# A change to a kernel

A Trainium2 kernel in raw Bass. Each change is traced through the code before it is run; then its result is given, and at the end why.

## The inputs

From the reference program:

~~~python
D_MODEL = 1024
BATCH = 1
SEQ = 1024
DEPTH = 2
DEC_BATCH = 8
DEC_SEQ = 4
PAST_LEN = 256
PAGE_SIZE = 128
N_A_LAYERS = DEPTH // 2
N_B_LAYERS = DEPTH - N_A_LAYERS
D_RNN = D_MODEL
N_RG_BLOCKS = 8
RG_BLOCK = D_RNN // N_RG_BLOCKS
RG_CONV_W = 4
RG_C = 8.0
HEAD_DIM = 64
N_HEADS = D_MODEL // (2 * HEAD_DIM)
D_K = N_HEADS * 2 * HEAD_DIM
D_V = N_HEADS * 2 * HEAD_DIM
ATTN_SCALE = HEAD_DIM ** -0.5
D_FF = 3 * D_MODEL
FFN_CONV_W = 3
N_BUCKETS = 32
MAX_DISTANCE = 128
Q_BLOCK = 128
EPS = 1e-6
NEG_INF = -1e30
kernel_name = 'yoco_rglru_diffattn_step'
~~~

The reference program's inputs, by name, type and shape:

~~~text
x_prompt: float32 [1, 1024, 1024]
x_sample: float32 [8, 4, 1024]
state_rglru_h: float32 [1, 8, 1024]
state_rglru_conv: float32 [1, 8, 3, 1024]
state_ffn_conv: float32 [2, 8, 2, 6144]
cache_k: float32 [20, 128, 8, 2, 64]
cache_v: float32 [20, 128, 8, 128]
page_table: int32 [8, 2]
rel_bias: float32 [32, 8]
norm_mix: float32 [2, 1024]
norm_ffn: float32 [2, 1024]
final_norm: float32 [1024]
rg_w_in: float32 [1, 1024, 2048]
rg_conv_w: float32 [1, 4, 1024]
rg_conv_b: float32 [1, 1024]
rg_w_a: float32 [1, 8, 128, 128]
rg_b_a: float32 [1, 1024]
rg_w_x: float32 [1, 8, 128, 128]
rg_b_x: float32 [1, 1024]
rg_lambda: float32 [1, 1024]
rg_w_out: float32 [1, 1024, 1024]
kv_norm: float32 [1024]
w_kv: float32 [1024, 2048]
attn_w_q: float32 [1, 1024, 1024]
lam_q1: float32 [1, 64]
lam_k1: float32 [1, 64]
lam_q2: float32 [1, 64]
lam_k2: float32 [1, 64]
attn_subln: float32 [1, 128]
attn_w_o: float32 [1, 1024, 1024]
ffn_w_up: float32 [2, 1024, 6144]
ffn_conv_w: float32 [2, 3, 6144]
ffn_conv_b: float32 [2, 6144]
ffn_w_down: float32 [2, 3072, 1024]
~~~

## The kernel

This version passes the check below. Parts that the changes do not touch are left out, as marked.

~~~python
from contextlib import ExitStack
import numpy as np
import concourse.bass as bass
from concourse import mybir
P = 128
D = 1024
KT = D // P
SEQ = 1024
NB, NS = 8, 4
TS = NB * NS
T = SEQ + TS
NCH = 3
CH = T // NCH
# ... lines 14 to 18 left out
HD = 64
DFF = 3072
FT = DFF // P
GROUPS = FT // 2
RW = 4
FW = 3
# ... lines 25 to 168 left out
C_RGB = C_RGW + RW * KT
# ... lines 170 to 179 left out
QUARTERS = 4
# ... lines 181 to 236 left out
BANK, TURN = places()
FINAL = 5 * KT
FLO = (0, 400, 800)
FW_ = (400, 400, 256)
def final_cols(c):
    return slice(FLO[c], FLO[c] + FW_[c])
def root_cols(c):
    return slice(FLO[c] // QUARTERS, (FLO[c] + FW_[c]) // QUARTERS)
# ... lines 245 to 248 left out
def program(nc, I, O, S):
# ... lines 250 to 252 left out
    with ExitStack() as ctx:
        top = [(nc.sbuf_base + 63) // 64 * 64]
        def at(name, shape, dt, offset):
            assert offset + 4 * int(np.prod(shape[1:])) <= nc.sbuf_usable_end, name
            return nc.alloc_sbuf_tensor_at(name, shape, dt, offset=offset)
# ... lines 258 to 275 left out
        ONES = sb("ones", [P, P])
        IDENT = sb("ident", [P, P])
        PICK = sb("first_rows", [P, P])
        EPSC = sb("eps", [P, 1])
        CARRY = sb("carriers", [P, 15])
        HBA = sb("half_b_a", [P, KT])
        HBX = sb("half_b_x", [P, KT])
        SP2 = sb("softplus_twice", [P, KT])
        SPM = sb("softplus_minus_4", [P, KT])
        SPT = sb("softplus_tmp", [P, 4, KT])
        NLAM = sb("neg_lambda", [P, 4])
        SUBG = sb("subln_scaled", [P, 1])
# ... lines 288 to 295 left out
        RINV = sb("inverse_rms", [P, T])
        l0 = top[0]
        LINEW = 1088
        Z = [sb(f"line{i}", [P, LINEW]) for i in range(7)]
        sb("behind_lines", [P, 192])
        c0 = top[0]
        XC1 = sb("xc1", [P, LINEW])
# ... lines 303 to 320 left out
        CONVT = at("conv_tmp", [P, LINEW], F32,
                   n0 - 4 * LINEW)
# ... lines 323 to 326 left out
        def region(lo, hi):
            o = [lo]
            def place(name, shape, dt=F32):
                t = at(name, shape, dt, o[0])
                o[0] += (4 * int(np.prod(shape[1:])) + 31) // 32 * 32
# ... lines 332 to 337 stand in the diff
        W2LO = [wr(f"last_w_lo{s}", [P, KT, P], F32R) for s in range(2)]
        er = region(l0 + 7 * 4 * LINEW, f0)
        tiles_at = [region(h1, n0)] * 6 + [region(l0, l0 + 2 * 4 * LINEW)] * 6 + [er] * 12
        SHI, SLO = {}, {}
        for n, (j, s, low) in enumerate((j, s, low) for s in (1, 2, 3) for j in range(4) for low in range(2)):
            (SLO if low else SHI)[s, j] = tiles_at[n](f"s{s}_{'lo' if low else 'hi'}{j}", [P, CH], F32R)
# ... lines 344 to 349 left out
        zr, cr, fr = region(l0, c0), region(c0, c1), region(g0, end)
        RT = at("roots_by_third", [P, CH], F32, l0 + 5 * 4 * LINEW)
        RQ = at("roots_by_quarter", [P, QT + TS], F32, l0 + 3 * 4 * LINEW)
        QHI, QLO, KHI, KLO = ([] for _ in range(4))
        for p, place in enumerate((xr, yr)):
            for name, hi, lo in (("q", QHI, QLO), ("k", KHI, KLO)):
                hi.append(place(f"{name}_high{p}", [P, SEQ], F32R))
                lo.append(place(f"{name}_low{p}", [P, SEQ], F32R))
        KC = xr("k_pages", [P, NB * NPG, PAGE])
        VC = xr("v_pages", [P, NB * NPG, P])
        KS = xr("k_sample", [P, TS])
# ... lines 361 to 373 left out
        SMK = cr("sample_mask", [P, TS + 2])
        OQ = fr("o_q", [P, 2, 8, P])
        OSM = fr("o_sample", [P, NH, TS])
        OSQ = fr("o_sample_sq", [P, NH, TS])
        SW = fr("sample_w_t", [P, NPG, TS])
        SWN = fr("sample_w_new_t", [P, TS])
        SOUT = fr("sample_out", [P, SBB, P])
        SC1 = fr("sample_c1", [P, NPG, TS])
        SCN = fr("sample_c1_new", [TS, TS])
# ... lines 383 to 387 left out
        PS = ctx.enter_context(nc.psum_tensor("psum", [P, 8, 512], F32))
# ... lines 389 to 396 left out
        sq_done, sum_done, sum_mm, root_done = (
            sem(n) for n in ("sq_done", "sum_done", "sum_mm", "root_done"))
# ... lines 399 to 405 left out
        line_mm, line_read, row_out, line_out = (
            sem(n) for n in ("line_mm", "line_read", "row_out", "line_out"))
# ... lines 408 to 411 left out
        FULL = dict(u_state=2 * FT, u_used=2 * FT, tap_done=2 * FT, vc_ready=FT, gc_ready=FT, gg_ready=FT, hf_ready=FT,
                    hh_ready=FT, hl_ready=FT, tail_out=16, op_hi=len(OP), op_lo=LOWS["op_lo"], dve_lo=LOWS["dve_lo"], mm=len(STEP),
# ... lines 414 to 421 left out
            def at(self, name, n):
                return FSEMS[name], n + self.l * FULL[name]
# ... lines 424 to 443 left out
        pick_set, quarter_ready, spread_mm, spread_read = (
            sem(n) for n in ("pick_set", "quarter_ready", "spread_mm", "spread_read"))
        third_ready, third_mm, third_read = (
            sem(n) for n in ("third_ready", "third_mm", "third_read"))
# ... lines 448 to 460 left out
        def as_acc(line):
            return line.rearrange("p (c t) -> p c t", c=NCH)
# ... lines 463 to 517 left out
                wait_half(eng, l, op)
        def first_third(line):
            return line[:, FW - 1:FW - 1 + CH]
        def h_hi(f):
# ... lines 522 to 527 stand in the diff
            eng.wait_ge(ev_done, EV[e] + 1)
        def wait_event_read(eng, *e):
            eng.wait_ge(ev_free[BANK[e]], TURN[e] + 1)
        def wait_weights_read(eng, g):
# ... lines 532 to 550 left out
        def _(sp):
# ... lines 552 to 554 left out
            def pairs(lo, hi):
                for u in range(lo, hi):
# ... lines 557 to 612 left out
            def sample_bias(h):
                for r in range(NS):
                    off = REL0 - PAST - r
                    sp.dma_start(SBI[r:P:NS, TS:SCOLS + NS],
# ... lines 617 to 671 left out
            for c, lo in ((c, lo) for c in range(NCH) for lo in range(0, KT, 2)):
# ... lines 673 to 675 left out
                sp.dma_start(O["y"][:, lo:hi, cols], X[:, lo:hi, cols]).then_inc(y_out, 16)
            sp.wait_ge(y_out, 16 * NCH * KT // 2)
# ... lines 678 to 682 left out
        def _(pool):
            pool.memset(ONES[:, :], 1.0).then_inc(pool_const, 1)
            pool.memset(EPSC[:, :], EPS).then_inc(pool_const, 1)
# ... lines 686 to 742 left out
            def split_scaled(n):
                u = U_A + n
                s = u % 2
                if n < 2:
                    pool.wait_ge(*FS[0].at("mm", max(SLOTS_END[2 * n:2 * n + 2])))
# ... lines 748 to 762 left out
            def low_qk(n):
                h, k = divmod(n, 3)
                hi, lo = ((QHI, QLO), (KHI, KLO))[k]
                pool.wait_ge(qkh_done, 2 * h + k + 1)
                pool.tensor_tensor(lo[h % 2][:, :], RAW[n % 2][:, 0:SEQ], hi[h % 2][:, :].bitcast(F32),
# ... lines 768 to 786 left out
        def _(pe):
            def product(s, k, a, hi, lo, start, stop, whi=WHI, wlo=WLO):
                for c in range(NCH):
                    for w, r, first, final in ((whi, hi, True, False), (wlo, hi, False, False),
                                               (whi, lo, False, True)):
# ... lines 792 to 795 left out
            def unit(u, a, lows=None, release=False):
                pe.wait_ge(w_lo, whole(u))
                wait_room(pe, a)
                if lows is None and not release:
                    s = u % 2
                    for c in range(NCH):
                        cols = slice(c * CH, (c + 1) * CH)
# ... lines 803 to 809 left out
                for k in range(KT):
                    if lows is not None:
                        pe.wait_ge(nlo_done, lows + k + 1)
                    last = product(u % 2, k, a, XNH[:, k, :], XNL[:, k, :], k == 0, k == KT - 1)
                    if release and k < KT - 1:
# ... lines 815 to 830 stand in the diff
                pe.wait_ge(dve_const, 1)
                for c in range(2):
                    last = pe.matmul(PS[0:NH, 6 + c, :], TAB[:, :], HOT[:, c * 512:(c + 1) * 512],
# ... lines 834 to 844 left out
            def first(j, ks):
                for k in ks:
                    for w, r in ((WHI, XNH), (WLO, XNH), (WHI, XNL)):
# ... lines 848 to 854 left out
                        for c in range(NCH):
# ... lines 856 to 867 left out
            norm_sum(0)
# ... lines 869 to 898 left out
            def ffn(l, norm, a_end):
                q = FS[l]
                def block(z, op, k, hi, lo, start):
# ... lines 902 to 904 left out
                    return pe.matmul(out, op_hi(op)[:, k, :], lo, start=False, stop=True, skip_group_check=True)
                def ready(op):
                    wait_low(pe, l, op)
                def straight(f, val):
                    if f:
                        pe.wait_ge(*q.at("k_read", 2 * f - 1 + val))
                    for k in range(KT):
# ... lines 912 to 915 left out
                        if k % 4 == 3:
                            last.then_inc(q["mm"], 1)
                def part(z, op, hi, lo, start):
                    ready(op)
                    for k in range(4):
                        last = block(z, op, k, hi[k], lo[k], start and k == 0)
                    last.then_inc(q["mm"], 1)
# ... lines 923 to 929 left out
                        pe.wait_ge(*q.at("s_lo", S_AT[3, s]))
                def pair(f):
                    a = up_banks(f)
# ... lines 933 to 939 stand in the diff
                            pe.wait_ge(*q.at("a_read", 2))
                        else:
                            pe.wait_ge(*q.at("x_read", outs_before(f)))
# ... lines 943 to 976 left out
                def first_pair():
                    wait_read(pe, a_end - 2)
                    def tiles(val, half, thirds):
                        op = (("b12", "b22") if val else ("b11", "b21"))[half], 0
                        ready(op)
                        for k in range(4 * half, 4 * half + 4):
                            if not val:
                                pe.wait_ge(*q.at("xl", k + 1))
                            for c in thirds:
                                cols = slice(c * CH, (c + 1) * CH)
                                last = block((2, 5, 7)[c] if val else (0, 1, 6)[c], op, k % 4, XNH[:, k, cols],
                                             XNL[:, k, cols], k == 0)
                        return last
# ... lines 990 to 999 stand in the diff
                        pe.wait_ge(*q.at(what, n))
                def down(g, outs, pair_before):
                    for o in outs:
# ... lines 1003 to 1017 left out
                        for c in range(NCH):
# ... lines 1019 to 1025 left out
                        last.then_inc(q["mm"], 1)
# ... lines 1027 to 1042 left out
            for k in range(KT):
                last = product((U_A + 1) % 2, k, A_A + 1, XNH[:, k, :], XNL[:, k, :], k == 0,
                               k == KT - 1)
                if k == 6:
                    pe.wait_ge(root_done, 4)
                    pe.wait_ge(sum_done, (KT - 1) * 3)
                    for c in range(NCH):
                        sums = pe.matmul(PS[32 * c:32 * (c + 1), 6, 0:CH], ONES[:, 0:32],
                                         Z[2][:, c * CH:(c + 1) * CH], start=True, stop=True)
                    sums.then_inc(sum_mm, 1)
# ... lines 1053 to 1059 stand in the diff
                    last = pe.matmul(PS[:, (6, 7, 2)[c], 0:CH], PICK[rows, :], RT[rows, :],
                                     start=True, stop=True)
                last.then_inc(third_mm, 1)
            pos = [0]
            def fill(n):
                for j in range(pos[0], min(pos[0] + n, PRODUCTS)):
                    q, k = divmod(j, KT)
                    m, c = divmod(q, NCH)
# ... lines 1068 to 1075 left out
                    s, cols = (U_A + m) % 2, slice(c * CH, (c + 1) * CH)
# ... lines 1077 to 1089 left out
            def scores(g):
# ... lines 1091 to 1101 left out
                for b in range(0, n, 512):
                    w = min(512, n - b)
                    for j, (q, k) in enumerate(((QHI, KHI), (QLO, KHI), (QHI, KLO))):
                        for c in range(2):
                            rows = slice(c * HD, (c + 1) * HD)
                            last = pe.matmul(PS[:, 2 + 2 * c + b // 512, 0:w],
                                             q[p][rows, i * P:(i + 1) * P], k[p][rows, b:b + w],
# ... lines 1109 to 1139 left out
            def sample_scores(h):
# ... lines 1141 to 1144 left out
                for bb in range(SBB):
                    for j in range(SG):
                        b = SG * bb + j
                        pe.matmul(PS[32 * j:32 * (j + 1), z, 0:TS], QP[:, 32 * b:32 * (b + 1)], KS[:, :],
                                  start=(bb == 0), stop=(bb == SBB - 1))
                for bb in range(SBB):
                    for j in range(SG):
                        b = SG * bb + j
                        last = pe.matmul(PS[32 * j:32 * (j + 1), z, TS:SCOLS],
# ... lines 1154 to 1157 left out
            def sample_weights(h):
                z = open_event("weights", h)
                pe.transpose(PS[0:TS, z, 3 * P:4 * P], RAW[(3 * h + 2) % 2][:, SEQ:T], IDENT[:, :])
                pe.wait_ge(spn_done, h + 1)
                pe.transpose(PS[0:TS, z, 0:P], SPR[:, 0:TS], IDENT[:, :])
                for g in range(NPG):
                    last = pe.transpose(PS[:, z, (g + 1) * P:(g + 2) * P],
                                        SPR[:, TS + g * P:TS + (g + 1) * P], IDENT[:, :])
# ... lines 1166 to 1191 left out
            def project(k, j, chunks):
# ... lines 1193 to 1195 left out
                for c in chunks:
                    cols = slice(c * CH, (c + 1) * CH)
# ... lines 1198 to 1203 left out
                                     start=False, stop=(k == KT - 1))
                if k == KT - 1:
                    last.then_inc(acc_done, 1)
# ... lines 1207 to 1213 stand in the diff
                if g >= 2:
                    turn_weights(g - 2)
                if g >= 3:
# ... lines 1217 to 1236 left out
            pe.matmul(PS[:, z, 0:NH * TS], ONES[:, :], OSQ[:, :, :].rearrange("p h t -> p (h t)"),
# ... lines 1238 to 1253 left out
            project(6, 0, range(NCH))
# ... lines 1255 to 1258 left out
            project(7, 0, range(NCH))
            for k in range(6, NH):
                project(k, 1, range(NCH))
# ... lines 1262 to 1292 left out
            def final_sums(c, z, line, first, end):
                n = FW_[c] // QUARTERS
                for j in range(QUARTERS):
                    lo = FLO[c] + n * j
                    last = pe.matmul(PS[32 * j:32 * (j + 1), z, 0:n], ONES[:, 0:32],
                                     line[:, lo:lo + n], start=first, stop=end)
                if end:
                    last.then_inc(fin_mm, 1)
            def final_spread(c, z):
                pe.wait_ge(fin_inv, c + 1)
                pe.wait_ge(picks_set, 1 + QUARTERS)
                n = FW_[c] // QUARTERS
                for j in range(QUARTERS):
# ... lines 1306 to 1308 left out
            pe.wait_ge(root_done, 8)
# ... lines 1310 to 1330 left out
        def _(act):
            step = Steps(act, act_step)
            def square(r, k):
                if k >= 2:
                    act.wait_ge(sum_done, (KT - 1) * r + max(1, k - 2))
                act.activation(squares(r, k), X[:, k, :], ACT.Square).then_inc(sq_done, 1)
            def high(gain, k):
# ... lines 1338 to 1344 stand in the diff
                act.activation(RINV[:, SEQ:T], PS[:, y, lo:lo + TS], ACT.Sqrt, bias=EPSC[:, :],
                               scale=1.0 / D).then_inc(root_done, 1)
            def norm_after_units(l, r, a0, gain, released):
                q = FS[l]
                def base(j):
                    act.activation(STMP[j][:, 0], X[:, j, CH:2 * CH], ACT.Copy, scale=col(gain + j)
                                   ).then_inc(q["s_base"], 1)
                def s_high(j, s):
                    act.wait_ge(*q.at("s_sum", 4 * j + s))
                    out = SHI[s, j] if s == 4 else SHI[s, j][:, :]
                    act.activation(out, STMP[j][:, s % 4], ACT.Copy).then_inc(q["s_hi"], 1)
                def row_high(k):
                    act.activation(XNH[:, k, :], X[:, k, :], ACT.Copy, scale=col(gain + k)).then_inc(q["xh"], 1)
# ... lines 1358 to 1376 left out
                row_high(KT - 1)
                act.activation(CARRY[:, 11 + 2 * l:12 + 2 * l], EPSC[:, :], ACT.Sqrt)
                for op in (("b12", 0), ("b22", 0)):
# ... lines 1380 to 1394 stand in the diff
                act.activation(op_hi(op) if out is None else out, op_src(op), ACT.Copy).then_inc(FS[l]["op_hi"], 1)
            def top(l, op):
                if l and op[:2] == ("d", GROUPS - 1):
                    act.wait_ge(*FS[l].at("mm", STEP["p4", FT - 1] + 1))
                    wait_src(act, l, op)
                    weights_top(l, op, last_hi(op[2]))
                else:
                    act.wait_ge(*FS[l].at("mm", SLOT[op][1]))
                    wait_src(act, l, op)
                    weights_top(l, op)
            def copied(l, f, step):
                act.wait_ge(*FS[l].at("mm", STEP[step, f] + 1))
                z = up_banks(f) + (step == "p5")
                to = {"p1": Z[2][:, 0:CH], "p5": Z[4][:, FW - 1 + CH:FW - 1 + 2 * CH], "p6": Z[4][:, FW - 1:FW - 1 + CH]}
                act.activation(to[step], PS[:, z, 0:CH], ACT.Copy).then_inc(FS[l]["copied"], 1)
            act.wait_ge(pool_const, 4)
            act.activation(CARRY[:, 10:11], EPSC[:, :], ACT.Copy)
            def raw(n):
                act.wait_ge(sum_done, KT - 1)
                wait_acc(act, acc_rec(n))
                act.activation(as_acc((Z[1], Z[3])[n][:, 0:T]), acc(acc_rec(n)), ACT.Copy
                               ).then_inc(acc_free[acc_rec(n) % 2], 1)
            def bias_line():
                act.wait_ge(line_mm, 1)
                act.activation(BLN[:, 0:SEQ].rearrange("h (c n) -> h c n", c=2), PS[0:NH, 6:8, :],
                               ACT.Copy, scale=-1.0).then_inc(line_read, 1)
                act.wait_ge(line_read, 1)
                act.wait_ge(dve_const, 3)
                act.dma_start(S["row"], BLN[:, :]).then_inc(row_out, 16)
            def weights_high(u):
# ... lines 1425 to 1430 left out
                act.activation(WHI[:, s], WRAW[:, s], ACT.Copy).then_inc(w_hi, 1)
# ... lines 1432 to 1439 left out
            act.activation(SPT[:, 1], SPT[:, 0], ACT.Exp, scale=-1.0).then_inc(act_const, 1)
            root(0)
# ... lines 1442 to 1447 left out
            def tap(n):
                act.wait_ge(rec_used, n + 1)
                act.activation(samples(Z[4], RW - 1)[:, :, 0:RW - 1], RST[:, n], ACT.Copy
# ... lines 1451 to 1457 left out
                act.activation(taps_line(n)[:, 0:m], Z[4][:, 0:m], ACT.Identity, scale=col(C_RGW + n),
                               bias=col(C_RGB + n)).then_inc(rec_tap, 1)
            def xc_high(n):
# ... lines 1461 to 1463 left out
                act.activation(XCH[:, :], XCS[n % 2][:, 0:T], ACT.Copy).then_inc(xch_ready, 1)
# ... lines 1465 to 1468 left out
            def tanh_a(n):
# ... lines 1470 to 1474 left out
                act.activation(as_acc(Z[6][:, 0:T]), acc(acc_diag(n)), ACT.Tanh, scale=0.5,
                               bias=HBA[:, n:n + 1]).then_inc(acc_free[acc_diag(n) % 2], 1)
            def tanh_x(n):
                wait_acc(act, acc_diag(n) + 1)
                act.wait_ge(h_done, n + 1)
                act.activation(as_acc(Z[1][:, 0:T]), acc(acc_diag(n) + 1), ACT.Tanh, scale=0.5,
                               bias=HBX[:, n:n + 1]).then_inc(acc_free[(acc_diag(n) + 1) % 2], 1)
            def decay(n):
                wait_read(act, acc_diag(n))
                act.activation(Z[2][:, 0:T], Z[6][:, 0:T], ACT.Tanh, scale=SP2[:, n:n + 1],
                               bias=SP2[:, n:n + 1]).then_inc(s_ready, 1)
                act.activation(Z[3][:, 0:T], Z[6][:, 0:T], ACT.Exp, scale=SPM[:, n:n + 1],
                               bias=SPM[:, n:n + 1]).then_inc(exp_ready, 1)
            def decay_root(n):
                act.wait_ge(s_ready, n + 1)
                act.activation(Z[2][:, 0:T], Z[2][:, 0:T], ACT.Sqrt).then_inc(sqrt_ready, 1)
# ... lines 1491 to 1493 left out
            def y_high(k):
                act.wait_ge(y_done, k + 1)
                act.wait_ge(xn_free, k + 1) if k < KT - 1 else wait_acc(act, acc_gate(KT - 1))
                act.activation(XNH[:, k, :], Y[:, k, :], ACT.Copy).then_inc(nhi_done, 1)
# ... lines 1498 to 1549 left out
            def ffn(l):
                q = FS[l]
                m = SEQ + NB * (FW - 1 + NS)
                def state(f, v):
                    if f:
                        act.wait_ge(*q.at("u_used", 2 * f - 1 + v))
                    act.activation(samples(Z[4 + v], FW - 1)[:, :, 0:FW - 1], FST[:, v * FT + f], ACT.Copy
                                   ).then_inc(q["u_state"], 1)
                def tap(f, v):
# ... lines 1559 to 1563 left out
                    act.activation((Z[6], Z[3])[v][:, 0:m], Z[4 + v][:, 0:m], ACT.Identity,
                                   scale=col(w), bias=col(w + FW * 2 * FT)).then_inc(q["tap_done"], 1)
# ... lines 1566 to 1568 left out
                def high_h(f):
                    act.wait_ge(*q.at("hf_ready", f + 1))
                    if f == FT - 1:
                        act.wait_ge(*q.at("mm", STEP["p4", f] + 1))
                    elif f >= 3:
                        act.wait_ge(*q.at("mm", STEP["d", (f - 3) // 2, KT - 1] + 1))
                    act.activation(h_hi(f), Z[2][:, 0:T], ACT.Copy).then_inc(q["hh_ready"], 1)
# ... lines 1576 to 1634 left out
            for k in range(KT):
                act.wait_ge(*FS[0].at("x_read", KT * (GROUPS - 1) + k + 1))
                act.activation(XNH[:, k, :], X[:, k, :], ACT.Copy).then_inc(nhi_done, 1)
            act.dma_start(S["x"], X[:, :, :]).then_inc(x_out, 16)
            for k in range(KT):
                square(2, k)
            wait_acc(act, A_A)
            act.activation(as_acc(RAW[0][:, :]), acc(A_A), ACT.Copy).then_inc(acc_free[A_A % 2], 1)
# ... lines 1643 to 1649 stand in the diff
                h, k = divmod(n, 3)
                wait_raw(act, n)
                if h >= 2:
# ... lines 1653 to 1655 left out
                act.activation((QHI, KHI)[k][h % 2][:, :], RAW[n % 2][:, 0:SEQ], ACT.Copy
                               ).then_inc(qkh_done, 1)
            def sample_queries(h):
# ... lines 1659 to 1662 left out
                for c in range(2):
                    q = slice(c * HD, (c + 1) * HD)
                    for bb in range(SBB):
                        o = bb * (P + NS) + 8 * c
                        new = RAW[3 * h % 2][q, SEQ + bb * SG * NS:SEQ + (bb + 1) * SG * NS]
                        last = act.activation(
                            QP[q, o:o + P].rearrange("p (j y) -> p j y", j=SG)[:, :, 0:NS],
                            new.rearrange("p (j s) -> p j s", j=SG), ACT.Copy)
                last.then_inc(qs_done, 1)
            def keys_out(h):
# ... lines 1673 to 1676 left out
                act.activation(KS[:, :], RAW[n % 2][:, SEQ:T], ACT.Copy).then_inc(ks_done, 1)
            def values_out(h):
# ... lines 1679 to 1681 left out
                for half in range(2):
                    wait_event(act, "v", h, half)
                    act.activation(V[h % 2][:, 4 * half:4 * half + 4, :].rearrange("p t e -> p (t e)"),
                                   PS[:, bank(("v", h, half)), :], ACT.Copy
                                   ).then_inc(ev_free[BANK["v", h, half]], 1)
            def weights_back(g):
# ... lines 1688 to 1690 left out
                for half in range(halves(g)):
                    e = ("w", g, half)
                    wait_event(act, *e)
                    lo, hi = 512 * half, min(n, 512 * half + 512)
                    act.activation(WTS[g % 2][:, lo:hi], PS[:, bank(e), 0:hi - lo], ACT.Copy
                                   ).then_inc(ev_free[BANK[e]], 1)
            def exponentials(g):
                h, i = g // 8, tile_of(g)
                for c in range(2):
                    act.wait_ge(ttr_done, 2 * g + c + 1)
                    pr = PR[c][g % (4 - 2 * c)][:, 0:(i + 1) * P]
                    act.activation(pr, pr, ACT.Exp, scale=-1.0, bias=MX[:, g % 4, c:c + 1],
# ... lines 1703 to 1710 left out
            def deviation(h):
                act.wait_ge(var_done, h + 1)
                act.activation(SM[:, 2], SM[:, 1], ACT.Sqrt, scale=1.0 / P).then_inc(std_done, 1)
            def output_back(h, half):
# ... lines 1715 to 1718 left out
                act.activation(OTB[half][:, :], PS[:, bank(e), :], ACT.Copy,
                               scale=SUBG[:, :]).then_inc(ev_free[BANK[e]], 1)
# ... lines 1721 to 1723 left out
            def output_high(h, half):
                e = ("ot", h, half)
                wait_event(act, *e)
                act.activation(XNH[:, h, 512 * half:512 * (half + 1)], PS[:, bank(e), :], ACT.Copy,
                               scale=SUBG[:, :]).then_inc(nhi_done if half else oth_done, 1)
            def sample_exponentials(h):
                wait_event_read(act, "scores", h)
                act.activation(SPR[:, :], SPR[:, :], ACT.Exp, scale=-1.0, bias=SST[:, 0:1],
                               accum_out=SST[:, 1:2]).then_inc(sexp_done, 1)
            def sample_second(h):
# ... lines 1734 to 1737 left out
                for g in range(NPG + 1):
                    rows = TS if g == 0 else P
                    out = SCN[:, :] if g == 0 else SC1[:, g - 1, :]
                    act.activation(out.rearrange("p (j r) -> p j r", j=SG),
                                   PS[0:rows, bank(e), g * P:(g + 1) * P].rearrange(
# ... lines 1743 to 1750 left out
            def sample_back(h):
# ... lines 1752 to 1755 left out
                act.activation(SOUT[:, :, :].rearrange("p b e -> p (b e)"), PS[:, bank(e), 0:SBB * P],
                               ACT.Copy).then_inc(ev_free[BANK[e]], 1)
# ... lines 1758 to 1807 left out
            act.activation(OSQ[:, :, :].rearrange("p h t -> p (h t)"),
                           PS[:, bank(("squares",)), 0:NH * TS], ACT.Sqrt,
                           scale=1.0 / P, bias=EPSC[:, :]).then_inc(ev_free[BANK["squares",]], 1)
            weights_back(STEPS - 1)
            act.wait_ge(son_done, 1)
            act.activation(XNH[:, :, SEQ:T], OSM[:, :, :], ACT.Copy, scale=SUBG[:, :]
# ... lines 1814 to 1830 left out
            def final_root(c, z):
                act.wait_ge(fin_mm, c + 1)
                act.activation(RQ[:, root_cols(c)], PS[:, z, 0:FW_[c] // QUARTERS], ACT.Sqrt,
                               bias=EPSC[:, :], scale=1.0 / D).then_inc(fin_root, 1)
            act.activation(CARRY[:, 9:10], EPSC[:, :], ACT.Sqrt)
            for c in range(NCH):
# ... lines 1837 to 1844 left out
        def _(dve):
            step = Steps(dve, dve_step)
            MUL, ADD, SUB = ALU.mult, ALU.add, ALU.subtract
            def conv_first(src, tmp, taps, bias, hist):
                n = SEQ + NB * (hist + NS)
                if bias is not None:
                    step(dve.tensor_scalar(tmp[:, 0:n], src[:, 0:n], taps[0], bias, MUL, ADD))
# ... lines 1852 to 1861 left out
            def evac_line(a, line, hist, i=None, m=0):
# ... lines 1863 to 1865 left out
                dve.tensor_tensor(line[:, hist:hist + c2].rearrange("p (c t) -> p c t", c=2),
                                  PS[:, b:b + 2, 0:CH],
                                  RINV[:, 0:c2].rearrange("p (c t) -> p c t", c=2), MUL)
                dve.tensor_tensor(line[:, hist + c2:hist + SEQ], PS[:, b + 2, 0:left],
                                  RINV[:, c2:SEQ], MUL)
                dve.tensor_tensor(samples(line, hist)[:, :, hist:hist + NS],
                                  PS[:, b + 2, left:CH].rearrange("p (b s) -> p b s", b=NB),
                                  RINV[:, SEQ:T].rearrange("p (b s) -> p b s", b=NB), MUL
                                  ).then_inc(acc_free[a % 2], 1)
            def evac(a, line, i=None, m=0):
                wait_acc(dve, a, i, m)
                dve.tensor_tensor(as_acc(line), acc(a), as_acc(RINV[:, :]), MUL
                                  ).then_inc(acc_free[a % 2], 1)
            def add_square(r, k):
                if k:
                    dve.wait_ge(sq_done, KT * r + k + 1)
                    if k > 1:
                        dve.wait_ge(sum_done, (KT - 1) * r + k - 1)
                    dve.tensor_tensor(Z[2][:, 0:T], squares(r, 0) if k == 1 else Z[2][:, 0:T],
                                      squares(r, k), ADD).then_inc(sum_done, 1)
            def low(m, gain, k):
# ... lines 1887 to 1892 stand in the diff
            def low_plain(done, k):
                dve.wait_ge(nhi_done, done + k + 1)
                dve.tensor_tensor(XNL[:, k, :], X[:, k, :], XNH[:, k, :].bitcast(F32), SUB
                                  ).then_inc(nlo_done, 1)
# ... lines 1897 to 1905 left out
            dve.memset(PICK[:, :], 0.0).then_inc(pick_set, 1)
            dve.wait_ge(pick_set, 1)
            for j in range(QUARTERS):
                dve.memset(PICK[32 * j:32 * j + 1, :], 1.0).then_inc(pick_set, 1)
# ... lines 1910 to 1931 left out
            step(dve.reciprocal(TT, TT))
# ... lines 1933 to 1935 left out
            inverse(0)
# ... lines 1937 to 1950 left out
            def scaled_line(n):
                src = (TI, A_)[n]
                wait_read(dve, acc_rec(n))
                dve.tensor_tensor(REC[:, RW - 1:RW - 1 + SEQ], src[:, 0:SEQ], RINV[:, 0:SEQ], MUL)
                dve.tensor_tensor(samples(REC, RW - 1)[:, :, RW - 1:RW - 1 + NS],
                                  src[:, SEQ:T].rearrange("p (b s) -> p b s", b=NB),
                                  RINV[:, SEQ:T].rearrange("p (b s) -> p b s", b=NB), MUL
# ... lines 1958 to 2102 left out
            def norm_after_units(l, r, a0, gain):
# ... lines 2104 to 2115 left out
                def s_low(j, s):
                    dve.wait_ge(*q.at("s_hi", S_AT[j, s]))
                    hi, lo = (SHI[s, j], SLO[s, j]) if s == 4 else (SHI[s, j][:, :], SLO[s, j][:, :])
                    dve.tensor_tensor(lo, STMP[j][:, s % 4], hi.bitcast(F32), SUB).then_inc(q["s_lo"], 1)
# ... lines 2120 to 2139 left out
                    row_low(k)
                add_to_x(a0 + KT - 1, KT - 1)
                for s in (1, 2, 3):
                    s_low(2, s)
# ... lines 2144 to 2149 stand in the diff
                if l == 0:
# ... lines 2151 to 2157 stand in the diff
                c, o = final_piece(n)
                x = X[:, o, final_cols(c)]
                dve.wait_ge(fin_done, n + 1)
                dve.tensor_tensor(x, PS[:, n % 6, 0:FW_[c]], x, ADD).then_inc(fin_read, 1)
            def x_add(l, g, o):
                dve.wait_ge(*FS[l].at("mm", STEP["d", g, o] + 1))
# ... lines 2164 to 2166 left out
            def ffn(l, s_low):
                q = FS[l]
                h0, left = FW - 1, SEQ - 2 * CH
                def plain_third(f, v):
                    line = Z[4 + v]
                    dve.wait_ge(*q.at("mm", STEP[("k1b" if v else "k2b") if f else ("g2" if v else "v2"), f] + 1))
# ... lines 2173 to 2175 left out
                    dve.tensor_tensor(line[:, h0 + 2 * CH:h0 + SEQ], PS[:, z, 0:left], RINV[:, 2 * CH:SEQ], MUL)
                    dve.tensor_tensor(samples(line, h0)[:, :, h0:h0 + NS],
                                      PS[:, z, left:CH].rearrange("p (b s) -> p b s", b=NB),
                                      RINV[:, SEQ:T].rearrange("p (b s) -> p b s", b=NB), MUL
                                      ).then_inc(q["k_read"], 1)
                def gate_first(f):
                    line = Z[5][:, h0:h0 + CH]
                    dve.wait_ge(*q.at("copied", copies(f, "p1")))
                    dve.wait_ge(*q.at("mm", STEP["p2", f] + 1))
# ... lines 2185 to 2187 left out
                    step(dve.tensor_tensor(line, line, RINV[:, 0:CH], MUL))
                def value_first(f):
                    line = Z[4][:, h0:h0 + CH]
                    dve.wait_ge(*q.at("copied", copies(f, "p6")))
                    dve.wait_ge(*q.at("mm", STEP["p3", f] + 1))
                    dve.tensor_tensor(line, line, PS[:, up_banks(f) + 1, 0:CH], ADD).then_inc(q["b_read"], 1)
                def value_second(f):
                    line = Z[4][:, h0 + CH:h0 + 2 * CH]
                    dve.wait_ge(*q.at("copied", copies(f, "p5")))
                    dve.wait_ge(*q.at("mm", STEP["p7", f] + 1))
                    dve.tensor_tensor(line, line, PS[:, up_banks(f), 0:CH], ADD).then_inc(q["a_read"], 1)
                def value_scaled(f):
# ... lines 2200 to 2202 left out
                    step(dve.tensor_tensor(both, both, RINV[:, 0:2 * CH], MUL))
                def gate_second(f):
                    dve.wait_ge(*q.at("mm", STEP["p4", f] + 1))
                    dve.tensor_tensor(Z[5][:, h0 + CH:h0 + 2 * CH], PS[:, up_banks(f), 0:CH], RINV[:, CH:2 * CH],
                                      MUL).then_inc(q["a_read"], 1)
                def first_thirds(v, banks, read):
                    dve.wait_ge(*q.at("mm", STEP["g2" if v else "v2", 0] + 1))
                    for c in range(2):
                        dve.tensor_tensor(Z[4 + v][:, h0 + c * CH:h0 + (c + 1) * CH], PS[:, banks[c], 0:CH],
                                          RINV[:, c * CH:(c + 1) * CH], MUL).then_inc(q[read[c]], 1)
# ... lines 2213 to 2322 left out
            dve.memset(VS[:, :], 0.0).then_inc(q_zero, 1)
            dve.memset(SWN[:, :], 0.0).then_inc(q_zero, 1)
            dve.wait_ge(mask_in, 16)
            step(dve.scalar_tensor_tensor(CROW[:, :], SMK[:, TS + 1:TS + 2], NLAM[:, 3:4],
# ... lines 2327 to 2335 stand in the diff
            evac(A_A + 1, RAW[1][:, :])
            def low_first(n):
                hi, lo = ((QHI, QLO), (KHI, KLO))[n]
                dve.wait_ge(qkh_done, n + 1)
                dve.tensor_tensor(lo[0][:, :], RAW[n][:, 0:SEQ], hi[0][:, :].bitcast(F32), SUB
# ... lines 2341 to 2354 left out
            def evac_chunks(upto):
                for q in range(taken[0], upto):
                    m, c = divmod(q, NCH)
                    n = m + 2
                    cols = slice(c * CH, (c + 1) * CH)
# ... lines 2360 to 2362 left out
                    if n % 3 == 0:
                        dve.scalar_tensor_tensor(RAW[n % 2][:, cols], PS[:, chunk_bank(q), 0:CH], -HD ** -0.5,
                                                 RINV[:, cols], MUL, MUL).then_inc(raw_done, 1)
                    else:
                        dve.tensor_tensor(RAW[n % 2][:, cols], PS[:, chunk_bank(q), 0:CH], RINV[:, cols], MUL
# ... lines 2368 to 2396 left out
            def combine(g):
# ... lines 2398 to 2402 left out
                step(dve.reciprocal(SM[:, 3, 0:1], SSUM[:, h % 2, 1, i:i + 1]))
# ... lines 2404 to 2415 left out
            def scaled(h):
                dve.wait_ge(std_done, h + 1)
                step(dve.reciprocal(SM[:, 2], SM[:, 2]))
# ... lines 2419 to 2421 left out
            def sample_biases(h):
                dve.wait_ge(sb_in, 16 * NS * (h + 1))
                dve.tensor_tensor(SBI[:, 0:TS].rearrange("p (b s) -> p b s", b=NB),
                                  SBI[:, SCOLS:SCOLS + NS].unsqueeze(1).to_broadcast([P, NB, NS]),
                                  SMK[:, 0:TS].rearrange("p (b s) -> p b s", b=NB), ADD
# ... lines 2427 to 2546 left out
            def final_inverse(c):
                dve.wait_ge(fin_root, c + 1)
                dve.reciprocal(RQ[:, root_cols(c)], RQ[:, root_cols(c)]).then_inc(fin_inv, 1)
# ... lines 2550 to 2622 left out
def kernel(x_prompt, x_sample, state_rglru_h, state_rglru_conv, state_ffn_conv, cache_k, cache_v,
# ... lines 2624 to 2668 left out
    I = {k: nc.dram_tensor(f"in_{k}", v.shape, dt.from_np(v.dtype), kind="ExternalInput").ap()
         for k, v in inputs.items()}
    O = {k: nc.dram_tensor(f"out_{k}", s, dt.float32, kind="ExternalOutput").ap()
         for k, s in _OUTPUTS.items()}
    S = {k: nc.dram_tensor(f"scratch_{k}", s, dt.float32, kind="Internal").ap()
         for k, s in {"x": (P, KT, T), "row": (NH, LINE), "line": (NH, P * LINE),
                       "o": (P, NH, SEQ)}.items()}
# ... lines 2676 to 2678 left out
    def rows(a):
# ... lines 2680 to 2690 left out
~~~

## The check

Each version is built for the chip and then run in the instruction-level simulator with its race detector on. The run must end, and the outputs must be finite and agree with the reference within bounds. A version can fail by a data race, a semaphore race, a deadlock, NaN or inf, wrong values, a read of memory that it has not written, or a refusal by the build. The simulator fills memory that was never written with NaN and refuses most reads of bytes that still belong to an earlier tile.

## Change 1, to the kernel above

~~~diff
--- before.py
+++ after.py
@@ -332,6 +332,7 @@
                 assert o[0] <= hi, name
                 return t
             return place
+        SROOT = at("roots_in_sum_line", [P, CH], F32, l0 + 2 * 4 * LINEW)
         PICKS = at("first_rows_apart", [P, QUARTERS, P], F32, l0 + 4 * 4 * LINEW)
         wr = region(n0, n1)
         W2HI = [wr(f"last_w_hi{s}", [P, KT, P], F32R) for s in range(2)]
@@ -522,6 +523,12 @@
             return XNH[:, KT - 1, :] if f == FT - 1 else HHI[:, f % 3, :]
         def h_lo(f):
             return XNL[:, KT - 1, :] if f == FT - 1 else HLO[:, f % 3, :]
+        def spreads(r):
+            return 3 if r == 1 else 7
+        def spread_pieces():
+            b = SEQ - 2 * CH >> 1
+            return [(0, PS[:, 3, 0:CH], 0, CH), (1, PS[:, 4, 0:CH], 0, CH), (2, PS[:, 3, CH:CH + b], 0, b),
+                    (2, PS[:, 4, CH:CH + b], b, b), (2, PS[:, 0, CH:CH + TS], 2 * b, TS)]
         def squares(r, k):
             return Z[(3, 6)[k % 2] if r % 2 else k % 2][:, 0:T]
         def wait_event(eng, *e):
@@ -815,16 +822,32 @@
                         last.then_inc(xn_free, 1)
                 last.then_inc(acc_done, 1)
             def norm_sum(r):
-                z, y, lo = (6, 2, CH) if r == 0 else (3, 5, CH)
-                if r:
-                    pe.wait_ge(root_done, 2 * r)
-                if r == 1:
-                    pe.wait_ge(line_read, 1)
+                z, y, lo = 6, 2, CH
                 pe.wait_ge(sum_done, (KT - 1) * (r + 1))
                 pe.matmul(PS[:, z, :], ONES[:, :], Z[2][:, 0:512], start=True, stop=True)
                 pe.matmul(PS[:, z + 1, :], ONES[:, :], Z[2][:, 512:SEQ], start=True, stop=True)
                 pe.matmul(PS[:, y, lo:lo + TS], ONES[:, :], Z[2][:, SEQ:T], start=True, stop=True
                           ).then_inc(sum_mm, 1)
+            def norm_thirds(r):
+                pe.wait_ge(root_done, 2 * r)
+                if r == 1:
+                    pe.wait_ge(line_read, 1)
+                pe.wait_ge(sum_done, (KT - 1) * (r + 1))
+                for c in range(NCH):
+                    last = pe.matmul(PS[32 * c:32 * (c + 1), 3, 0:CH], ONES[:, 0:32],
+                                     Z[2][:, c * CH:(c + 1) * CH], start=True, stop=True)
+                last.then_inc(sum_mm, 1)
+            def norm_spread(r):
+                pe.wait_ge(pick_set, 1 + QUARTERS)
+                pe.wait_ge(third_ready, r)
+                for i, (c, out, lo, n) in enumerate(spread_pieces()):
+                    if i == 2:
+                        pe.wait_ge(third_mm, spreads(r) - 1)
+                    rows = slice(32 * c, 32 * (c + 1))
+                    last = pe.matmul(out, PICK[rows, :], SROOT[rows, lo:lo + n], start=True, stop=True)
+                    if i < 2:
+                        last.then_inc(third_mm, 1)
+                last.then_inc(third_mm, 1)
             def bias_line():
                 pe.wait_ge(root_done, 2)
                 pe.wait_ge(tab_in, 32)
@@ -933,7 +956,7 @@
                     b, c = a + 1, a + 2
                     def p1():
                         if f == 1:
-                            pe.wait_ge(root_done, 2 * norm + 2)
+                            pe.wait_ge(third_read, 2 * norm)
                         elif half_down(f - 1):
                             pe.wait_ge(*q.at("x_read", outs_before(f) - 1))
                         elif f == 2:
@@ -990,10 +1013,9 @@
                     tiles(0, 0, range(NCH)).then_inc(q["mm"], 1)
                     tiles(0, 1, range(NCH)).then_inc(q["mm"], 1)
                     wait_read(pe, a_end - 1)
-                    norm_sum(norm)
-                    tiles(1, 0, (0, 2))
-                    pe.wait_ge(root_done, 2 * norm + 2)
-                    tiles(1, 0, (1,)).then_inc(q["mm"], 1)
+                    norm_thirds(norm)
+                    tiles(1, 0, range(NCH)).then_inc(q["mm"], 1)
+                    norm_spread(norm)
                     tiles(1, 1, range(NCH)).then_inc(q["mm"], 1)
                 def free_of_pair(f):
                     for what, n in (("a_read", 2 * f + 2), ("b_read", f + 1), ("c_read", f + 1)):
@@ -1053,7 +1075,7 @@
             last.then_inc(acc_done, 1)
             def spread_roots():
                 pe.wait_ge(pick_set, 1 + QUARTERS)
-                pe.wait_ge(third_ready, 1)
+                pe.wait_ge(third_ready, 2)
                 wait_read(pe, A_A)
                 for c in range(NCH):
                     rows = slice(32 * c, 32 * (c + 1))
@@ -1207,7 +1229,7 @@
             fill(KT)
             spread_roots()
             fill(LEAD - KT)
-            pe.wait_ge(third_read, 2)
+            pe.wait_ge(third_read, 4)
             for g in range(STEPS):
                 h, t = divmod(g, 8)
                 scores(g)
@@ -1338,7 +1360,12 @@
                 act.activation(XNH[:, k, :], X[:, k, :], ACT.Copy, scale=col(gain + k)
                                ).then_inc(nhi_done, 1)
             def root(r):
-                z, y, lo = (6, 2, CH) if r == 0 else (3, 5, CH)
+                if r:
+                    act.wait_ge(sum_mm, r + 1)
+                    act.activation(SROOT[0:32 * NCH, :], PS[0:32 * NCH, 3, 0:CH], ACT.Sqrt,
+                                   bias=EPSC[0:32 * NCH, :], scale=1.0 / D).then_inc(root_done, 2)
+                    return
+                z, y, lo = 6, 2, CH
                 act.wait_ge(sum_mm, r + 1)
                 act.activation(RINV[:, 0:SEQ].rearrange("p (b t) -> p b t", b=2), PS[:, z:z + 2, :],
                                ACT.Sqrt, bias=EPSC[:, :], scale=1.0 / D).then_inc(root_done, 1)
@@ -1380,15 +1407,19 @@
                     act.wait_ge(acc_done, a0 + KT)
                     wait_src(act, l, op)
                     weights_top(l, op)
+                root(r)
                 for s in (2, 1, 3):
                     s_high(3, s)
                 top(l, ("b11", 1))
                 top(l, ("b21", 1))
-                root(r)
                 act.activation(CARRY[:, 12 + 2 * l:13 + 2 * l], EPSC[:, :], ACT.Gelu_apprx_tanh)
                 act.wait_ge(*q.at("mm", STEP["v1", 0] + 1))
                 for j in range(4):
                     s_high(j, 4)
+                    if j == 0:
+                        act.wait_ge(third_mm, spreads(r))
+                        act.activation(RINV[:, 0:2 * CH].rearrange("p (c t) -> p c t", c=2), PS[:, 3:5, 0:CH], ACT.Copy
+                                       ).then_inc(third_read, 1)
             def weights_top(l, op, out=None):
                 if OP[op] == EARLY:
                     act.wait_ge(*FS[l].at("op_lo", EARLY))
@@ -1643,7 +1674,7 @@
             act.wait_ge(sum_mm, 3)
             act.activation(RT[0:32 * NCH, :], PS[0:32 * NCH, 6, 0:CH], ACT.Sqrt, bias=EPSC[0:32 * NCH, :],
                            scale=1.0 / D).then_inc(root_done, 2)
-            act.wait_ge(third_mm, 1)
+            act.wait_ge(third_mm, 4)
             act.activation(RINV[:, 0:2 * CH].rearrange("p (b t) -> p b t", b=2), PS[:, 6:8, 0:CH], ACT.Copy
                            ).then_inc(third_read, 1)
             def high_qk(n):
@@ -1887,6 +1918,15 @@
                 dve.wait_ge(nhi_done, KT * m + k + 1)
                 dve.scalar_tensor_tensor(XNL[:, k, :], X[:, k, :], col(gain + k),
                                          XNH[:, k, :].bitcast(F32), MUL, SUB).then_inc(nlo_done, 1)
+            def inverse_thirds(r):
+                dve.wait_ge(root_done, 2 * r + 2)
+                dve.reciprocal(SROOT[0:32 * NCH, :], SROOT[0:32 * NCH, :]).then_inc(third_ready, 1)
+            def inverse_spread(r):
+                dve.wait_ge(third_mm, spreads(r))
+                dve.tensor_copy(RINV[:, 2 * CH:SEQ].rearrange("p (c t) -> p c t", c=2),
+                                PS[:, 3:5, CH:CH + (SEQ - 2 * CH) // 2])
+                dve.tensor_copy(RINV[:, SEQ:T], PS[:, 0, CH:CH + TS]).then_inc(third_read, 1)
+                dve.wait_ge(third_read, 2 * r)
             def inverse(r):
                 dve.wait_ge(root_done, 2 * r + 2)
                 step(dve.reciprocal(RINV[:, :], RINV[:, :]))
@@ -2144,6 +2184,7 @@
                 add_square(r, KT - 1)
                 row_low(KT - 1)
                 s_sums(3)
+                inverse_thirds(r)
                 for s in (2, 1, 3):
                     s_low(3, s)
                 weight_low(l, ("b11", 1))
@@ -2151,7 +2192,7 @@
                     dve.wait_ge(rg_out, 32)
                 first_sums(l, 1)
                 weight_low(l, ("b21", 1))
-                inverse(r)
+                inverse_spread(r)
                 return s_low
             first_lows = norm_after_units(0, 1, A_OUT, C_GFFN0)
             def final_add(n):
@@ -2327,9 +2368,9 @@
                                           SMK[:, TS:TS + 1], MUL, ADD))
             dve.wait_ge(root_done, 6)
             dve.reciprocal(RT[0:32 * NCH, :], RT[0:32 * NCH, :]).then_inc(third_ready, 1)
-            dve.wait_ge(third_mm, 1)
+            dve.wait_ge(third_mm, 4)
             dve.tensor_copy(RINV[:, 2 * CH:T], PS[:, 2, 0:CH]).then_inc(third_read, 1)
-            dve.wait_ge(third_read, 2)
+            dve.wait_ge(third_read, 4)
             wait_read(dve, A_A)
             dve.scalar_tensor_tensor(RAW[0][:, :], RAW[0][:, :], -HD ** -0.5, RINV[:, :], MUL, MUL
                                      ).then_inc(q0_ready, 1)
~~~

### Trace

1. Hunks in order.
   - `SROOT` [P, 352] is placed at `l0 + 2*4*LINEW`, the bytes of `Z[2]`.
   - `spreads` and `spread_pieces` cover PSUM banks 3, 4 and 0.
   - PE: `norm_sum` is cut to r = 0, and `norm_thirds` and `norm_spread` are new.
   - `p1` at f = 1 waits on `third_read`.
   - `first_pair` calls the new functions.
   - `spread_roots` waits `third_ready` 2; a later PE wait becomes `third_read` 4.
   - ACT: `root(r)` writes `SROOT`, moves before `s_high(3, s)`, and a copy into `RINV[:, 0:704]` follows `s_high(0, 4)`.
   - Mid-program ACT wait: `third_mm` 4.
   - DVE: `inverse_thirds` and `inverse_spread` are new and replace `inverse(r)`; mid-program waits become 4.

2. Shapes. T = 1056, CH = 352, and `SEQ - 2 * CH >> 1` parses as 320 >> 1 = 160. The pieces are bank 3 columns 0:352, bank 4 columns 0:352, bank 3 columns 352:512 from `SROOT` 0:160, bank 4 columns 352:512 from 160:320, and bank 0 columns 352:384 from 320:352. Each stays in one 512-column bank, and together they cover 1056 columns.

3. Do the semaphore totals fit? `third_mm`: r = 1 adds 1+1+1 = 3, `spread_roots` makes 4, r = 3 makes 7. `spreads` returns 3 and 7, the inner wait asks 2 and 6, and the mid waits ask 4. `third_ready` goes 1, 2, 3, against waits of r = 1, 2 and r = 3. `third_read` goes 2, 4, 6, against `2 * norm` = 2, the two mid waits of 4, and 6. `root_done` goes 2, 4, 6, 8, against `2*r` and `2*r + 2`; the final PE wait for 8 still holds. `sum_mm` reaches 2 and 4, as `r + 1` asks. The counts agree.

4. Does a later increment blur a wait? All `third_mm` increments come from PE in order. The two `third_read` increments of a round come from ACT and DVE, and each round's waits ask for both. The next round's PE spread follows `pe.wait_ge(third_read, 2 * norm)`, so rounds do not mix.

5. Deadlock by the moved `root`? ACT waits on `sum_mm`, which comes from `norm_thirds` after `tiles(0, 0)` and `tiles(0, 1)`. Those use weights ("b11", 0) and ("b21", 0) and `xl` up to 8. `row_low(KT - 1)` and `add_square(r, KT - 1)` precede `inverse_thirds` on DVE. The DVE lows after it are only ("b11", 1) and ("b21", 1), which the first pair does not use. ACT has done the tops of ("b12", 0) and ("b22", 0) before `root(r)`, so `v1` can finish. `norm_spread` needs `third_ready`, from DVE, from ACT's `root`. No printed cycle exists; the helpers for the first lows are left out.

6. `SROOT` over `Z[2]`: is the sum line still being read? ACT writes after `sum_mm` r + 1, which rides on the last of the three matmuls that read `Z[2]`, and PE matmuls complete in program order. DVE inverts in place after `root_done`. PE reads rows 0:96, all written by ACT. The next printed `Z[2]` writer, `copied` for `p1`, follows `p1`'s wait on `third_read`. The place of `SHI[4, j]` is left out, so no claim is made on it.

7. Are the PE writes safe among themselves? `norm_thirds` uses column tiles 0, 32 and 64 of bank 3 over disjoint partitions, which is allowed. In `norm_spread`, row tile 0 goes to bank 3 and row tile 1 to bank 4; row tile 2 then touches both, but only after `pe.wait_ge(third_mm, spreads(r) - 1)`. The Trainium skill's PSUM page forbids different row tiles in one bank at the same time; this wait closes that. Bank 0 holds the finished first third of `tiles(0, …)`. `start=True` clears its bits but not its data, and nothing accumulates there afterwards.

8. Bank 0 readers: `first_thirds` on DVE comes after `inverse_spread`, whose wait on `third_mm` covers the write. Banks 2, 5 and 7 take `tiles(1, 1)`, apart from 3, 4 and 0. The old wait on `root_done` before `tiles(1, 0, (1,))` guarded bank 5, which the sums no longer use. It is worth noting that the old wait separated columns 0:352 from 352:384 of one bank, so sharing was treated per bank.

9. Who reads the spread banks? ACT: `act.wait_ge(third_mm, spreads(r))`, then a copy from `PS[:, 3:5, 0:CH]`. DVE: `dve.wait_ge(third_mm, spreads(r))`, then `tensor_copy` from `PS[:, 3:5, CH:CH + 160]`. Both read banks 3 and 4 on all 128 partitions, released by the same PE increment. Is there an order between them? ACT waits on nothing that DVE raises after its copy. DVE waits on `third_read` only after both of its copies have been issued: `dve.wait_ge(third_read, 2 * r)` is the last line. None exists.

10. Does a read beside a read matter? The columns are disjoint, so the bytes do not clash. The PSUM page, however, makes the bank × quadrant the unit, counts ScalarE-read with VectorE-read, and says disjoint columns still raise the collision and return wrong data. At r = 1, ACT needs only `s_high(0, 4)` and DVE only `weight_low` before the shared wait, so overlap is likely. The mid-program version gives ACT banks 6 and 7 and DVE bank 2, which keeps them apart; the new version does not.

11. Remaining places. The `RINV` writes by ACT (0:704) and DVE (704:1056) are disjoint, and DVE uses the line only after `third_read` 2 or 6. Earlier DVE readers of `RINV` precede `inverse_thirds` in the DVE queue, which feeds `third_ready`. DVE's first unsignalled copy is covered by the second's increment, since that queue is strict FIFO. Operands are legal: fp32, one PSUM input, starts 0, 32 and 64.

12. Weighing. Counts, values, lifetimes and progress hold on the printed lines. The one fault is the unordered reading of banks 3 and 4 by ACT and DVE, at r = 1 first and again at r = 3. The forecast is a PSUM bank conflict. The doubt is whether the detector counts two reads of disjoint columns.

Verdict before the run: it fails with a data race (chance of passing: 42 in 100).

### Result

The version failed with a data race.

~~~text
PsumBankConflict: PSUM bank conflict (core 0): Activation READ(psum) and the earlier DVE READ(psum) both use PSUM bank 3, partitions 0-31, and nothing orders them: the earlier instruction is DVE instruction #313 and engine Activation is only synchronized with DVE instructions through #305.
Prior Instruction I-25924 : DVE TensorCopy wait:S[third_mm]>=3 out=[dt.float32@inverse_rms_75_set+704:[[1056, 128], [1, 320]]] in=[dt.float32@psum_set+1888:[[4096, 128], [512, 2], [1, 160]]] 
Current Instruction I-21536 : ACT Activation wait:S[third_mm]>=3 out=[dt.float32@inverse_rms_75_set:[[1056, 128], [1, 704]]] in=[dt.float32@psum_set+1536:[[4096, 128], [512, 2], [1, 352]], 0, 1, 0] func=ActivationFunctionType.Copy  update:S[third_read]++1
~~~

## Trying a fix

Steps 9 and 10 found this: DVE instruction #313 is the `tensor_copy` in `inverse_spread`, the Activation READ is the new `RINV[:, 0:2 * CH]` copy, and Activation's knowledge ending at #305 confirms the missing order. DVE must wait for that copy's `third_read` increment before reading bank 3.

~~~diff
--- before.py
+++ after.py
@@ -1924,4 +1924,5 @@
             def inverse_spread(r):
                 dve.wait_ge(third_mm, spreads(r))
+                dve.wait_ge(third_read, 2 * r - 1)
                 dve.tensor_copy(RINV[:, 2 * CH:SEQ].rearrange("p (c t) -> p c t", c=2),
                                 PS[:, 3:5, CH:CH + (SEQ - 2 * CH) // 2])
~~~

Before DVE's copies `third_read` stands at 0 or 4, so 1 or 5 can come only from ACT's copy, and both banks become ordered in both rounds. DVE already waited for that increment at the end of `inverse_spread`, and ACT's printed path needs nothing from DVE's copies, so a new deadlock is unlikely. The remaining risk is a fault hidden behind the first, likely in left-out lines such as the place of `SHI[4, j]`. Passing is likely. Chance of passing: 80 in 100.

The patched version passed the check.

The pass confirms that the added wait closes the pair in both rounds, with no deadlock; it is a check result, as the patched version was not run on a chip. The patch cures the fault. The pair needs an order in either direction; the try's "DVE must wait" chose one of them. It gives up the overlap of ACT's copy with DVE's copies. The bank 0 copy of `RINV[:, SEQ:T]` now waits too, though only banks 3 and 4 needed the order.

## Why change 1 failed

The rule comes from the Trainium skill's PSUM page: two engines on one bank and quadrant at once collide, reads against reads and disjoint columns included. The check applies it to any unordered pair. Before the change only ACT's `root(r)` read these sums from PSUM; DVE's `inverse(r)` worked on `RINV` in SBUF.

By that page, overlapping reads on a chip bring error 1004 and mostly wrong data.

The trace in hindsight. The forecast was right. Step 9 decided it, with the shared release and no order between the copies; step 10 supplied the bank rule.

Step 10 has a false clause: "ACT needs only `s_high(0, 4)` and DVE only `weight_low` before the shared wait". After `inverse_thirds`, DVE also runs three `s_low(3, s)`, `first_sums(l, 1)`, a second `weight_low` and, for l = 0, a wait on `rg_out`. After `root(r)`, ACT also runs three `s_high(3, s)`, two `top`, the Gelu activation and a wait on `v1`. That leaves the step's "overlap is likely" without support, but the finding needs only the missing order.

Step 5's "The DVE lows after it are only ("b11", 1) and ("b21", 1)" is false for the same reason: the three `s_low(3, s)` also follow `inverse_thirds`. The forecast does not rest on it.

Steps 5, 8 and 11 rest partly on left-out lines, such as the body of `first_sums`. Step 12's doubt is settled: the detector counts two reads of disjoint columns. The message reports the site at r = 1, where `third_mm` is 3; the patched version orders both sites and ran to the end.

To carry over. When two different engines access PSUM, reading or writing, list the bank and quadrant of each access, not its columns. Where both match, look for a chain of semaphore waits from one access to the other; two waits on the same matmul increment do not order the accesses behind them.
